# A change to a kernel

A Trainium2 kernel in Tile for eight cores. Each change is traced through the code before it is run; then its result is given, and at the end why.

## The inputs

From the reference program:

~~~python
D_MODEL = 1024
BATCH = 1
SEQ = 1024
DEPTH = 1
MEM_LEN = 256
N_MLSTM_HEADS = 4
MLSTM_HEAD_DIM = 128
MLSTM_WIDTH = N_MLSTM_HEADS * MLSTM_HEAD_DIM
CONV_WIDTH = 4
MLSTM_CHUNK = 128
N_DIFF_HEADS = 4
DIFF_QK_DIM = 64
DIFF_V_DIM = 2 * DIFF_QK_DIM
DIFF_WIDTH = N_DIFF_HEADS * DIFF_V_DIM
Q_BLOCK = 128
N_MEM_HEADS = 4
MEM_HEAD_DIM = 128
MEM_WIDTH = N_MEM_HEADS * MEM_HEAD_DIM
MIX_WIDTH = MLSTM_WIDTH + DIFF_WIDTH + MEM_WIDTH
IN_WIDTHS = (MLSTM_WIDTH, MLSTM_WIDTH, MLSTM_WIDTH,
             2 * N_DIFF_HEADS * DIFF_QK_DIM, 2 * N_DIFF_HEADS * DIFF_QK_DIM, DIFF_WIDTH, DIFF_WIDTH,
             MEM_WIDTH, MEM_WIDTH)
IN_WIDTH = 4608
NORM_EPS = 1e-6
kernel_name = 'hybrid_mlstm_diffattn_memxattn'
_first_inputs = setup_float32
_narrow_inputs = setup_float32
~~~

The reference program's inputs, by name, type and shape, before any split over the cores:

~~~text
x: bfloat16 [1, 1024, 1024]
mem: bfloat16 [1, 256, 1024]
norm_g: bfloat16 [1, 1024]
w_in: bfloat16 [1, 1024, 4608]
conv_w: bfloat16 [1, 4, 512]
conv_b: bfloat16 [1, 512]
wq_m: bfloat16 [1, 4, 128, 128]
wk_m: bfloat16 [1, 4, 128, 128]
wv_m: bfloat16 [1, 4, 128, 128]
w_if: bfloat16 [1, 1536, 8]
b_if: bfloat16 [1, 8]
mnorm_g: bfloat16 [1, 512]
skip_m: bfloat16 [1, 512]
lam_q1: bfloat16 [1, 64]
lam_k1: bfloat16 [1, 64]
lam_q2: bfloat16 [1, 64]
lam_k2: bfloat16 [1, 64]
dnorm_g: bfloat16 [1, 512]
mem_norm_g: bfloat16 [1, 1024]
w_mem_kv: bfloat16 [1, 1024, 1024]
w_out: bfloat16 [1, 1536, 1024]
final_g: bfloat16 [1024]
~~~

## The kernel

This version passes the check below. Parts that the changes do not touch are left out, as marked.

~~~python
from collections import deque
from concourse import mybir, bass
from concourse.libnrt import PhysicalAddress, get_dma_mask_from_physical, logical_to_physical_core_id
from concourse.masks import make_identity
BF = mybir.dt.bfloat16
F32 = mybir.dt.float32
ALU = mybir.AluOpType
ACTF = mybir.ActivationFunctionType
AX = mybir.AxisListType
ENG = mybir.EngineType
GROUPS = [list(range(8))]
NEG = -1.0e30
EPS = 1e-6
HF = (slice(0, 512), slice(512, 1024))
def input_shard_spec():
    return {"x": (None, ("core_a", "core_b", "hbm"), None)}
def bc(ap, shape):
    return ap.to_broadcast(shape)
class Ctx:
    pass
class Banks:
    def __init__(self, nc, ps, wsb, hT, bufs):
        self.bufs = bufs
        self.nc, self.ps, self.wsb, self.hT, self.q = nc, ps, wsb, hT, deque()
    def bank(self, name, shape=(128, 512), dt=F32):
        return self.ps.tile(list(shape), dt, name=name, tag="b", bufs=self.bufs)
    def add(self, cost, fn):
        self.q.append((cost, fn))
    def fill(self, t):
        while self.q and t > 0:
            cost, fn = self.q.popleft()
            fn()
            t -= cost
    def projB(self, i, evac, name):
        for hf in range(2):
            box = []
            def step(k, hf=hf, box=box):
                if k == 0:
                    box.append(self.bank("%s%d" % (name, hf)))
                self.nc.tensor.matmul(box[0][:], self.wsb[:, i, k], self.hT[:, k, HF[hf]], start=(k == 0), stop=(k == 7))
            for k in range(8):
                self.add(0.263, lambda k=k, step=step: step(k))
            self.add(0, lambda hf=hf, box=box: evac(hf, box[0]))
    def projA(self, i, evac, name):
        for g in range(2):
            box = []
            def step(c, k, g=g, box=box):
                if not box:
                    box.append(self.bank("%s%d" % (name, g), (128, 4, 128)))
                t0 = (4 * g + c) * 128
                self.nc.tensor.matmul(box[0][:, c], self.hT[:, k, t0:t0 + 128], self.wsb[:, i, k],
                                      start=(k == 0), stop=(k == 7))
            for c in range(4):
                for k in range(8):
                    self.add(0.066, lambda c=c, k=k, step=step: step(c, k))
            self.add(0, lambda g=g, box=box: evac(g, box[0]))
    def silu2(self, i, th, z, name):
        def evac(h, p):
            self.nc.scalar.activation(out=th[:, HF[h]], in_=p[:], func=ACTF.Tanh, scale=0.5)
            self.nc.vector.scalar_tensor_tensor(out=z[:, HF[h]], in0=th[:, HF[h]], scalar=1.0, in1=p[:],
                                                op0=ALU.add, op1=ALU.mult)
        self.projB(i, evac, name)
def out_x(nc, g):
    g.po = [g.B.bank("po%d" % hf) for hf in range(2)]
    for hf in range(2):
        nc.tensor.matmul(g.po[hf][:], g.ident[:], g.xs[:, HF[hf]], start=True, stop=False)
def out_mm(nc, g, src, r0, w0):
    for r in range(4):
        for hf in range(2):
# ... lines 70 to 78 stand in the diff
    nc.vector.tensor_scalar(ss2[:, 2:3], ss2[:, 0:1], 1.0 / 1024, EPS, ALU.mult, ALU.add)
    nc.scalar.activation(out=junk[:, HF[1]], in_=po[1][:], func=ACTF.Square, accum_out=ss2[:, 1:2])
    nc.scalar.activation(out=ss2[:, 3:4], in_=ss2[:, 1:2], func=ACTF.Sqrt, scale=1.0 / 1024, bias=ss2[:, 2:3])
    nc.vector.tensor_tensor(out=pf[:, HF[1]], in0=po[1][:], in1=fgb[:, HF[1]], op=ALU.mult)
    nc.vector.reciprocal(ss2[:, 4:5], ss2[:, 3:4])
    nc.scalar.activation(out=yo[:, HF[0]], in_=pf[:, HF[0]], func=ACTF.Copy, scale=ss2[:, 4:5])
    nc.vector.tensor_scalar(yo[:, HF[1]], pf[:, HF[1]], ss2[:, 4:5], None, ALU.mult)
def first_proj(nc, g, hook):
    cc, hT4, p0 = g.cc, g.hT4, g.p0
    for c in range(4):
        cc.wait_inc(cc.sems[c], g.inc, acquire=[hT4[:, 2 * c:2 * c + 2]])
    xp = [g.B.bank("p0_ps%d" % hf) for hf in range(2)]
    for k, hf in [(k, hf) for k in range(6) for hf in range(2)] + [(6, 0), (7, 0), (6, 1), (7, 1)]:
        if k == 6 and hf == 0:
            hook()
        nc.tensor.matmul(xp[hf][:], g.wsb[:, 0, k], g.hT[:, k, HF[hf]], start=(k == 0), stop=(k == 7))
    nc.scalar.copy(p0[:, 4:516], xp[0][:])
    nc.scalar.copy(p0[:, 516:1028], xp[1][:])
def mem_setup(nc, g):
    mss, mem, mn, memT, gT_, prmT, B, junk, ident = g.mss, g.mem, g.mn, g.memT, g.gT_, g.prmT, g.B, g.junk, g.ident
    for a in range(2):
        nc.scalar.activation(out=junk[:], in_=mem[:, a], func=ACTF.Square, accum_out=mss[:, a:a + 1])
    nc.vector.memset(g.wg[:], 0.0)
    nc.vector.memset(g.p0[:, 0:4], 0.0)
    nc.vector.tensor_scalar(g.brow[:], bc(g.identf[0:8, 7:8], [8, 512]), 0.5, None, ALU.mult)
    nc.vector.tensor_scalar(mss[:, 0:2], mss[:, 0:2], 1.0 / 1024, EPS, ALU.mult, ALU.add)
    nc.scalar.activation(out=mss[:, 2:4], in_=mss[:, 0:2], func=ACTF.Sqrt)
    nc.scalar.activation(out=g.warm[:, 0:1], in_=g.warm[:, 1:2], func=ACTF.Tanh)
# ... lines 107 to 116 left out
    nc.tensor.transpose(pt_ps[:], g.prm[:], ident[0:8, 0:8])
    nc.scalar.copy(prmT[:], pt_ps[:])
    for j in range(4):
        nc.vector.tensor_scalar(g.diagw[:, j], ident[:], prmT[:, j:j + 1], 0.5, ALU.mult, ALU.mult)
    nc.vector.tensor_scalar(g.mgh[:], prmT[:, 4:6], 0.5, None, ALU.mult)
    for a in range(2):
        nc.vector.tensor_tensor(out=memT[:, :, a * 128:(a + 1) * 128], in0=mps[a][:],
                                in1=bc(gT_[:, 8:16].unsqueeze(2), [128, 8, 128]), op=ALU.mult)
    g.warm_pe(2, B.bank("wpm"))
def kernel(tc, ins, outs):
# ... lines 127 to 133 left out
    with tc.sbuf_pool(name="pool", bufs=1) as pool:
        def sb(shape, dt, name):
            return pool.tile(shape, dt, name=name)
# ... lines 137 to 141 left out
        nc.scalar.dma_start(out=prg[0:8, :], in_=ins["norm_g"][0].rearrange("(k p) -> k p", p=128))
        nc.scalar.dma_start(out=prg[8:16, :], in_=ins["mem_norm_g"][0].rearrange("(k p) -> k p", p=128))
        prm = sb([8, 128], BF, "prm")
        nc.vector.memset(prm[:], 0.0)
# ... lines 146 to 158 stand in the diff
        load_w(0)
        load_w(1)
        wm = sb([128, 3, 128], BF, "wm")
        wif = sb([128, 3, 8], BF, "wif")
        warm = sb([128, 2], F32, "warm")
        nc.vector.memset(warm[:], 1.0)
        nc.scalar.activation(out=warm[:, 0:1], in_=warm[:, 1:2], func=ACTF.Sqrt)
        ident = sb([128, 128], BF, "ident")
        make_identity(nc, ident[:])
        identf = sb([128, 128], F32, "identf")
        nc.gpsimd.tensor_copy(identf[:], ident[:])
        nc.gpsimd.dma_start(out=prm[0:4, :], in_=ins["conv_w"][0][:, bass.ds(hcol, 128)])
        for r, n in ((4, "mnorm_g"), (5, "skip_m"), (6, "dnorm_g"), (7, "conv_b")):
            nc.gpsimd.dma_start(out=prm[r:r + 1, :], in_=ins[n][:, bass.ds(hcol, 128)])
        maskT = sb([128, 128], BF, "maskT")
        nc.vector.memset(maskT[:], 0.0)
        nc.gpsimd.affine_select(out=maskT[:], in_=maskT[:], compare_op=ALU.is_ge, fill=NEG, base=0,
# ... lines 176 to 181 left out
        hT = sb([128, 8, 1024], BF, "hT")
        hT4 = hT[:].rearrange("p k (r t) -> p k r t", t=128)
        prmT = sb([128, 8], F32, "prmT_sb")
        mss = sb([128, 6], F32, "mss")
        memT = sb([128, 8, 256], BF, "memT")
        mn = [sb([128, 1024], BF, "mn%d" % a) for a in range(2)]
        wT = sb([128, 3, 128], BF, "wT")
        wg = sb([128, 2, 16], BF, "wg")
        diagw = sb([128, 4, 128], BF, "diagw")
        brow = sb([8, 512], BF, "brow")
        mgh = sb([128, 2], F32, "mgh")
        p0 = sb([128, 1028], BF, "p0")
        recv = sb([128, 8, 16], F32, "recv")
        ycall = sb([128, 8, 128], BF, "ycall")
        half = (slice(0, 64), slice(64, 128))
        w_out_sb = sb([128, 12, 1024], BF, "w_out_sb")
        fgb = sb([128, 1024], BF, "fgb")
# ... lines 199 to 209 stand in the diff
                nc.scalar.activation(out=junk[:, 0:512], in_=xs[:, 0:512], func=ACTF.Square, accum_out=ssa[:, 0:1])
                nc.vector.scalar_tensor_tensor(out=junk[:, 512:], in0=xs[:, 512:], scalar=1.0, in1=xs[:, 512:],
                                               op0=ALU.mult, op1=ALU.mult, accum_out=ssa[:, 1:2])
                nc.vector.tensor_scalar(ssa[:, 1:2], ssa[:, 1:2], 1.0 / 1024, EPS, ALU.mult, ALU.add)
                nc.scalar.activation(out=ssa[:, 2:3], in_=ssa[:, 0:1], func=ACTF.Sqrt, scale=1.0 / 1024, bias=ssa[:, 1:2])
                nc.vector.reciprocal(ssa[:, 3:4], ssa[:, 2:3])
                wps = B.bank("wps")
                def warm_pe(n, wps):
                    for _ in range(n):
                        nc.tensor.matmul(wps[:], ident[:], xs[:, 0:512], start=True, stop=True)
                for hf in range(2):
                    nc.vector.tensor_scalar(xn[:, HF[hf]], xs[:, HF[hf]], ssa[:, 3:4], None, ALU.mult)
                warm_pe(3, wps)
                pg_ps = B.bank("pg_ps", (128, 16), BF)
                nc.tensor.transpose(pg_ps[:], prg[:], ident[0:16, 0:16])
                nc.scalar.copy(gT_[:], pg_ps[:])
                xT = []
                for c in range(4):
                    p = B.bank("xT%d" % c, (128, 2, 128), BF)
                    for k in range(2):
                        nc.tensor.transpose(p[:, k], xn[:, (2 * c + k) * 128:(2 * c + k + 1) * 128], ident[:])
                    xT.append(p)
                warm_pe(5, wps)
                if True:
                    for c in range(4):
                        sl = slice(2 * c, 2 * c + 2)
                        nc.vector.tensor_tensor(out=mine[:, sl], in0=xT[c][:],
                                                in1=bc(gT_[:, sl].unsqueeze(2), [128, 2, 128]), op=ALU.mult)
                        inc = cc.remote_dma_broadcast_einops(hT4[:, sl], mine[:, sl], remote_sem=cc.sems[c],
                                                             repeat="R p k f -> S p k R f")
                    trig0 = cc.triggers[0]
            def after_bcast(dma):
                tc.add_manual_dep(dma.ins, trig0.ins.name, SYNC_DEP, reason="queue behind gather")
                return dma
            def load_tail(trig):
                ds = [nc.sync.dma_start(out=w_out_sb[:, 4 * i:4 * i + 4], in_=rows(ins["w_out"][0][i * 512:(i + 1) * 512, :], 4))
                      for i in (2, 0, 1)]
                ds.append(nc.sync.dma_start(out=fgb[:], in_=ins["final_g"][:].unsqueeze(0).to_broadcast([128, 1024])))
                for d in ds:
                    tc.add_manual_dep(d.ins, trig.ins.name, SYNC_DEP, reason="queue order")
            for n, v in list(locals().items()):
                setattr(g, n, v)
            def send_y(r):
                cc.remote_dma_broadcast_einops(yall[:], yT[:], remote_sem=cc.sems[r + 4], rearrange="R f S t -> S f R t")
            def mul_yc():
# ... lines 255 to 262 stand in the diff
                    g.B = Banks(nc, g.ps, wsb, hT, 8)
                    mlstm_arm(tc, nc, ins, g, ap)
            with cmp.Else():
                with tc.sbuf_pool(name="dpool", bufs=1) as ap, tc.psum_pool(name="dps", bufs=1) as g.ps:
                    g.B = Banks(nc, g.ps, wsb, hT, 4)
                    diff_arm(tc, nc, ins, g, ap)
            if True:
                for arm in tc.SwitchCoreId([ENG.Pool], n=128):
# ... lines 271 to 274 left out
                    if rank != 0:
                        cc.remote_dma(yy[:, rank], yo[:], remote_sem=cc.sems[7 + rank], pid=pa.pnc, routing_id=pa.rid,
                                      dma_engine_mask=get_dma_mask_from_physical(arm.pa.phys, d))
                    else:
                        cc.wait_entry_barrier(synchronizes=[yy[:]])
                        for r in range(1, 8):
                            n = bin(get_dma_mask_from_physical(phys(r), d)).count("1")
                            cc.wait_inc(cc.sems[7 + r], n, acquire=[yy[:, r]])
        with tc.If(pid == 0):
            nc.scalar.dma_start(out=out[0, 0:128, :], in_=yo[:])
            for r in (1, 2, 3, 4, 5, 6, 7):
                eng = nc.sync if r % 2 else nc.scalar
                eng.dma_start(out=out[0, r * 128:(r + 1) * 128, :], in_=yy[:, r])
def mlstm_arm(tc, nc, ins, g, pool):
    cc = g.cc
    sb = lambda shape, dt, name: pool.tile(shape, dt, name=name)
    ident, identf, maskT, wm, wg, memT, mgh = g.ident, g.identf, g.maskT, g.wm, g.wg, g.memT, g.mgh
    recv, yT, ycall, hT, xm = g.recv, g.yT, g.ycall, g.hT, g.p0
    SC = 128.0 ** -0.5
    B = g.B
    bank, add, fill, mm = B.bank, B.add, B.fill, nc.tensor.matmul
    bsel = sb([128, 8], BF, "bsel")
    nc.sync.dma_start(out=bsel[:], in_=ins["b_if"][:, :].to_broadcast([128, 8]))
    for j, n in enumerate(("wq_m", "wk_m", "wv_m")):
        g.after_bcast(nc.sync.dma_start(out=wm[:, j], in_=ins[n][0][bass.ds(g.head, 1), :, :].rearrange("o d e -> d (o e)")))
    g.after_bcast(nc.sync.dma_start(out=g.wif[:], in_=ins["w_if"][0].rearrange("(j c) g -> c j g", c=512)[bass.ds(g.hcol, 128)]))
    g.after_bcast(g.load_w(3))
# ... lines 302 to 308 stand in the diff
    nc.gpsimd.memset(onesf[:], 1.0)
    zf = sb([128, 128], F32, "zf")
    nc.gpsimd.memset(zf[:], 0.0)
    tri = sb([128, 128], F32, "tri")
    nc.gpsimd.affine_select(out=tri[:], in_=onesf[:], compare_op=ALU.is_ge, fill=0.0, base=0,
                            pattern=[[1, 128]], channel_multiplier=-1)
    selc = sb([40, 8, 128], BF, "selc")
    nM2 = sb([40, 128], BF, "nM2")
    nc.gpsimd.memset(selc[:], 0.0)
    nc.gpsimd.memset(nM2[:], 0.0)
    for r0 in (0, 32):
        nc.gpsimd.tensor_copy(selc[r0:r0 + 8], bc(identf[r0:r0 + 8, r0:r0 + 8].unsqueeze(2), [8, 8, 128]))
# ... lines 321 to 323 left out
    xcv = sb([128, 1024], BF, "xcv")
    thc = sb([128, 1024], BF, "thc")
    gsb = sb([128, 8, 16], F32, "gsb")
    kn = sb([128, 8, 128], BF, "kn")
    va = sb([128, 8, 129], BF, "va")
# ... lines 329 to 338 stand in the diff
    vm = sb([128, 2, 129], BF, "vm")
    nc.gpsimd.memset(vm[:, :, 128:129], 1.0)
    mxn = sb([128, 8], F32, "mxn")
    dgm = sb([128, 8, 128], BF, "dgm")
    pT = sb([128, 2, 1024], BF, "pT")
    ocn = sb([128, 8, 128], BF, "ocn")
    rdc = sb([128, 8], F32, "rdc")
    ycT = sb([128, 8, 128], BF, "ycT")
    warm2 = sb([128, 1], F32, "warm2")
    def q_rows(lhs, rhs, evac, name):
        for h in range(2):
            def go(h=h):
                p = bank("%s%d" % (name, h), (128, 4, 128))
                for c in range(4):
                    mm(p[:, c], lhs(4 * h + c), rhs(4 * h + c), start=True, stop=True)
                evac(h, p)
            add(0.27, go)
    def q_cols(w, src, evac, name):
        for hf in range(2):
            def go(hf=hf):
                p = bank("%s%d" % (name, hf))
                mm(p[:], w, src[:, HF[hf]], start=True, stop=True)
                evac(hf, p)
            add(0.263, go)
    def act_copy(dst, scale=1.0):
        return lambda h, p: nc.scalar.activation(out=dst(h), in_=p[:], func=ACTF.Copy, scale=scale)
    def dve_copy(dst, scale=1.0):
        return lambda h, p: nc.vector.tensor_scalar(dst(h), p[:], scale, None, ALU.mult)
# ... lines 367 to 372 stand in the diff
            cv.append(p)
# ... lines 374 to 438 stand in the diff
        gts = sb([128, 16], F32, "gts")
        R_ = sb([128, 9], F32, "R_")
        nc.vector.memset(R_[:, 0:1], 0.0)
        nc.vector.memset(P_[:, 0:1], 0.0)
        nc.vector.tensor_reduce(out=gts[:], in_=recv[:, 0:4].rearrange("p r f -> p f r"), axis=AX.X, op=ALU.add)
        gt2 = gts[:].rearrange("p (c a) -> p c a", a=2)
        f_ap, i_ap = gt2[:, :, 1], gt2[:, :, 0]
# ... lines 446 to 479 stand in the diff
        nc.vector.tensor_copy(cmx[:], bc(Lm[:, 127:128], [8, 128]))
        fill(0.8)
# ... lines 482 to 494 stand in the diff
        nc.vector.tensor_copy(nM2[0:8, :], nM[:])
        nc.vector.tensor_tensor(out=nM2[32:40, :], in0=nM[:], in1=nM2[0:8, :], op=ALU.subtract)
        E = sb([128, 4, 8], F32, "E")
        Ee = sb([128, 4, 8], F32, "Ee")
        nc.vector.tensor_tensor(out=E[:, 0], in0=u, in1=R_[:, 1:9], op=ALU.subtract)
        nc.vector.tensor_tensor(out=E[:, 1], in0=R_[:, 0:8], in1=R_[:, 1:9], op=ALU.subtract)
# ... lines 501 to 520 stand in the diff
            p = bank("sc_ps%d" % h, (128, 4, 128))
            for c in range(4):
# ... lines 523 to 534 stand in the diff
                nc.vector.tensor_copy(Cf[:, 0], k)
            else:
                nc.vector.scalar_tensor_tensor(out=Cf[:, c], in0=Cf[:, c - 1], scalar=dec[:, c:c + 1], in1=k,
                                               op0=ALU.mult, op1=ALU.add)
            nc.gpsimd.tensor_copy(Cb[:, c], Cf[:, c])
        def w_go(h):
            nc.vector.tensor_tensor(out=W[:, 4 * h:4 * h + 4], in0=scp[h][:], in1=D[:, 4 * h:4 * h + 4], op=ALU.mult)
        def mst_go(a, hf):
            st = bank("mst%d_%d" % (a, hf))
            mm(st[:], kmT[:, a * 128:(a + 1) * 128], qcT[:, HF[hf]], start=True, stop=False)
            mm(st[:], ones_bf[:], dgm[:].rearrange("p c t -> p (c t)")[:, HF[hf]], start=False, stop=True)
            nc.scalar.activation(out=pT[:, a, HF[hf]], in_=st[:], func=ACTF.Exp)
        def av_go(c0):
            cs = range(c0, min(c0 + 3, 8))
            n = len(cs)
            p = bank("oc%d" % c0, (128, 3, 129))
            for c in cs:
                for a in range(2):
# ... lines 553 to 614 stand in the diff
        nc.vector.tensor_scalar(hs[:, 2], hs[:, 0], 1.0 / 128, None, ALU.mult)
        nc.vector.scalar_tensor_tensor(out=hs[:, 3], in0=hs[:, 2], scalar=-1.0, in1=hs[:, 2], op0=ALU.mult, op1=ALU.mult)
        nc.vector.scalar_tensor_tensor(out=hs[:, 3], in0=hs[:, 1], scalar=1.0 / 128, in1=hs[:, 3], op0=ALU.mult, op1=ALU.add)
        nc.vector.tensor_tensor(out=rd[:, 2], in0=s_, in1=s_, op=ALU.mult)
        nc.vector.scalar_tensor_tensor(out=rd[:, 2], in0=rd[:, 2], scalar=0.25, in1=hs[:, 3], op0=ALU.mult, op1=ALU.mult)
        nc.vector.tensor_scalar(rd[:, 2], rd[:, 2], 0.0, EPS, ALU.max, ALU.add)
        nc.scalar.activation(out=rd[:, 3], in_=rd[:, 2], func=ACTF.Sqrt)
# ... lines 622 to 630 stand in the diff
            nc.vector.tensor_scalar(yn[:, c], ht[:, c], hs[:, 2, c:c + 1], rd[:, 5, c:c + 1], ALU.subtract, ALU.mult)
            nc.scalar.activation(out=yn[:, 4 + c], in_=ht[:, 4 + c], func=ACTF.Identity, scale=rd[:, 5, 4 + c:5 + c],
# ... lines 633 to 645 stand in the diff
def diff_arm(tc, nc, ins, g, pool):
    cc = g.cc
    sb = lambda shape, dt, name: pool.tile(shape, dt, name=name)
    ident, p0, yT, ycall, half = g.ident, g.p0, g.yT, g.ycall, g.half
    B = g.B
    bank, add, fill, mm = B.bank, B.add, B.fill, nc.tensor.matmul
    lv = sb([128, 4, 64], BF, "lv")
    for j, n in enumerate(("lam_q1", "lam_k1", "lam_q2", "lam_k2")):
# ... lines 654 to 659 stand in the diff
    lm = sb([128, 4], F32, "lm")
    dg = sb([128, 1], F32, "dg")
    mask = sb([128, 128], BF, "mask")
    nc.gpsimd.memset(mask[:], 0.0)
    nc.gpsimd.affine_select(out=mask[:], in_=mask[:], compare_op=ALU.is_ge, fill=NEG, base=0,
# ... lines 665 to 667 left out
    va = sb([128, 8, 128], BF, "vda")
    kT = sb([128, 1024], BF, "kTd")
    on = sb([128, 8, 128], BF, "on")
    nmx = sb([128, 8, 2], F32, "nmx")
    ls = sb([128, 8, 2], F32, "ls")
    rl = sb([128, 8, 2], F32, "rl")
# ... lines 674 to 680 stand in the diff
        nc.scalar.activation(out=P[j][:, m, 0:n], in_=src, func=ACTF.Exp, bias=nmx[:, j, m:m + 1], accum_out=ls[:, j, m:m + 1])
    def S(j):
        t = slice(4 + j * 128, 4 + (j + 1) * 128)
        n = (j + 1) * 128
        P[j] = pool.tile([128, 2, 1024], BF, name="P%d" % j, tag="P", bufs=3)
        tile_ = None
        for m in range(2):
# ... lines 688 to 693 left out
            for g0 in range(0, n, 512):
                g1 = min(g0 + 512, n)
                mm(dst[:, g0:g1], p0[h, t], kT[h, g0:g1], start=True, stop=(g1 < n))
            mm(dst[:, n - 128:n], ident[:], mask[:], start=False, stop=True)
            if j >= 4:
                nc.vector.tensor_reduce(out=nmx[:, j, m:m + 1], in_=dst[:, 0:n], axis=AX.X, op=ALU.max, negate=True)
                exp_go(j, m, dst[:, 0:n], n)
        if j < 4:
            nc.vector.tensor_reduce(out=nmx[:, j], in_=tile_[:, :, 0:n], axis=AX.X, op=ALU.max, negate=True)
            for m in range(2):
                exp_go(j, m, tile_[:, m, 0:n], n)
    def C(j):
# ... lines 706 to 708 left out
        nc.gpsimd.tensor_scalar(dcs[j][:], ident[:], cf[:, j:j + 1], 1.0, ALU.mult, ALU.mult)
# ... lines 710 to 732 left out
    def Y2(j0, j1):
        op = bank("op%d" % j0, (128, 4, 128), BF)
        for j in range(j0, j1):
            nc.tensor.transpose(op[:, j - j0], on[:, j], ident[:])
        nc.vector.scalar_tensor_tensor(out=yT[:, j0:j1], in0=op[:, 0:j1 - j0], scalar=dg[:],
                                       in1=zd[:, j0 * 128:j1 * 128].rearrange("p (c t) -> p c t", t=128),
                                       op0=ALU.mult, op1=ALU.mult)
    def send_zc():
        cc.remote_dma_broadcast_einops(ycall[:], zc[:].rearrange("p (c t) -> p c t", t=128), remote_sem=cc.sems[5],
                                       rearrange="R f S t -> S f R t")
    with tc.manual_schedule(engines={ENG.PE, ENG.Activation, ENG.DVE, ENG.Pool}):
        nc.scalar.activation(out=g.warm[:, 0:1], in_=g.warm[:, 1:2], func=ACTF.Tanh)
        pt_ps = bank("prmT", (128, 8), BF)
        nc.tensor.transpose(pt_ps[:], g.prm[:], ident[0:8, 0:8])
        nc.scalar.copy(g.prmT[:], pt_ps[:])
        cc.wait_inc(cc.sems[4], 8, acquire=[g.recv[:]])
        first_proj(nc, g, lambda: None)
        def k_ev(h, p):
            if h:
                nc.vector.tensor_scalar(kT[:, HF[h]], p[:], 0.125, None, ALU.mult)
            else:
                nc.scalar.activation(out=kT[:, HF[h]], in_=p[:], func=ACTF.Copy, scale=0.125)
        B.projB(1, k_ev, "k_ps")
        fill(100)
        for j in range(2):
            nc.vector.tensor_tensor(out=lp[:, j], in0=lv[:, 2 * j], in1=lv[:, 2 * j + 1], op=ALU.mult)
        nc.vector.tensor_reduce(out=lm[:, 0:2], in_=lp[:], axis=AX.X, op=ALU.add)
        nc.scalar.activation(out=lm[:, 0:2], in_=lm[:, 0:2], func=ACTF.Exp)
        nc.vector.tensor_scalar(lm[:, 2:3], lm[:, 1:2], lm[:, 0:1], -0.2, ALU.subtract, ALU.add)
        nc.vector.tensor_scalar(dg[:], g.prmT[:, 6:7], 0.5 * 0.8, None, ALU.mult)
# ... lines 763 to 770 stand in the diff
            if 0 <= j - 1 < 8:
                C(j - 1)
            fill(FA[j])
            if 0 <= j - 2 < 8:
                T(j - 2)
            fill(FA[j])
            if 0 <= j - 3 < 8:
                A(j - 3)
            if j == 8:
                fill(100)
# ... lines 781 to 784 left out
            elif j > 8:
# ... lines 786 to 788 left out
        nc.scalar.activation(out=dj[:, 0:1], in_=lm[:, 0:1], func=ACTF.Sqrt)
        out_x(nc, g)
        g.mul_yc()
        out_mm(nc, g, g.yc, 0, 8)
        g.wait_y()
        out_mm(nc, g, g.yall, 4, 4)
        out_final(nc, g)
~~~

## The check

Each version is built for the chip and then run in the instruction-level simulator with its race detector on. The run must end, and the outputs must be finite and agree with the reference within bounds. A version can fail by a data race, a semaphore race, a deadlock, NaN or inf, wrong values, a read of memory that it has not written, or a refusal by the build. The simulator fills memory that was never written with NaN and refuses most reads of bytes that still belong to an earlier tile. Tile gives a tile its slot at its first write; tiles of one tag take their slots in the order in which the code first writes them, while other ready work may be reordered; a deadlock over slots is found when the kernel is built. The race detector takes semaphore waits and drains, with what follows from them, as order. Queue order serves between TensorE's matmuls and transposes, except in the row-tile case below; on another engine it does not order a compute instruction's write after an earlier compute instruction's read, whatever the distance. It also counts as data races, when nothing orders them, two engines on one PSUM bank and 32-partition quadrant, reads included; two matmuls from different row tiles of one tiling mode into one bank and quadrant; and two Pool instructions in which different Q7 cores both read or both write the same 16 partitions, the cores being counted from each operand's start partition. A wait on an engine's compute instruction covers its earlier compute instructions. Most reads of SBUF or PSUM bytes last written under another tensor's name are refused, padding included.

## Change 1, to the kernel above

~~~diff
--- before.py
+++ after.py
@@ -70,9 +70,10 @@
             nc.tensor.matmul(g.po[hf][:], src[:, r0 + r], g.w_out_sb[:, w0 + r, HF[hf]], start=False, stop=False)
 def out_final(nc, g):
     po, fgb, junk, yo = g.po, g.fgb, g.junk, g.yo
+    nc.vector.tensor_tensor(out=g.ym[:], in0=g.yall[:, 0:4], in1=g.zall[:, 4:8], op=ALU.mult)
     for hf in range(2):
         for r in range(4):
-            nc.tensor.matmul(po[hf][:], g.yall[:, r], g.w_out_sb[:, r, HF[hf]], start=False, stop=(r == 3))
+            nc.tensor.matmul(po[hf][:], g.ym[:, r], g.w_out_sb[:, r, HF[hf]], start=False, stop=(r == 3))
     ss2, pf = g.ss2, g.pf
     nc.scalar.activation(out=junk[:, HF[0]], in_=po[0][:], func=ACTF.Square, accum_out=ss2[:, 0:1])
     nc.vector.tensor_tensor(out=pf[:, HF[0]], in0=po[0][:], in1=fgb[:, HF[0]], op=ALU.mult)
@@ -146,13 +147,15 @@
         role = pid // 4
         head = pid % 4
         hcol = head * 128
-        wsb = sb([128, 5, 8, 128], BF, "wsb")
+        wsb = sb([128, 6, 8, 128], BF, "wsb")
         w_in = ins["w_in"][0]
         def load_w(i):
             if i == 3:
                 off = hcol + (1 - role) * 512 + 3072
             elif i == 4:
                 off = hcol + 4096
+            elif i == 5:
+                off = hcol + 1024
             else:
                 off = hcol + role * 1536 + 512 * i
             return nc.sync.dma_start(out=wsb[:, i], in_=rows(w_in[:, bass.ds(off, 128)], 8))
@@ -199,11 +202,13 @@
         yT = sb([128, 8, 128], BF, "yT")
         yall = sb([128, 8, 128], BF, "yall")
         yc = sb([128, 4, 128], BF, "yc")
+        zall = sb([128, 8, 128], BF, "zall")
+        ym = sb([128, 4, 128], BF, "ym")
         yo = sb([128, 1024], BF, "yo")
         ss2 = sb([128, 6], F32, "ss2")
         pf = sb([128, 1024], F32, "pf")
         yy = sb([128, 8, 1024], BF, "yy")
-        with tc.collective(replica_groups=GROUPS, shared_outs=[hT[:], recv[:], ycall[:], yall[:], yy[:]], sems=15) as cc:
+        with tc.collective(replica_groups=GROUPS, shared_outs=[hT[:], recv[:], ycall[:], yall[:], zall[:], yy[:]], sems=16) as cc:
             g.cc = cc
             with tc.psum_pool(name="ps", bufs=1) as ps, tc.manual_schedule(engines={ENG.PE, ENG.Activation, ENG.DVE}):
                 B = Banks(nc, ps, wsb, hT, 6)
@@ -255,8 +260,13 @@
                 cc.wait_inc(cc.sems[5], 16, acquire=[ycall[:]])
                 nc.gpsimd.tensor_tensor(out=yc[:], in0=ycall[:, 0:4], in1=ycall[:, 4:8], op=ALU.mult)
             def wait_y():
+                cc.wait_inc(cc.sems[15], 8, acquire=[zall[:, 4:8]])
                 cc.wait_inc(cc.sems[6], 8, acquire=[yall[:, 4:8]])
                 cc.wait_inc(cc.sems[7], 8, acquire=[yall[:, 0:4]])
+            def send_z(z):
+                cc.remote_dma_broadcast_einops(zall[:], z[:].rearrange("p (c t) -> p c t", t=128), remote_sem=cc.sems[15],
+                                               rearrange="R f S t -> S f R t")
+            g.send_z = send_z
             g.send_y, g.wait_y, g.mul_yc = send_y, wait_y, mul_yc
             with tc.If(pid < 4) as cmp:
                 with tc.sbuf_pool(name="mpool", bufs=1) as ap, tc.psum_pool(name="mps", bufs=1) as g.ps:
@@ -302,7 +312,6 @@
     wkv = sb([128, 2, 8, 128], BF, "wkv")
     for j in range(2):
         g.after_bcast(nc.sync.dma_start(out=wkv[:, j], in_=g.rows(ins["w_mem_kv"][0][:, bass.ds(g.hcol + 512 * j, 128)], 8)))
-    g.after_bcast(g.load_w(2))
     ones_bf = sb([128, 128], BF, "ones_bf")
     nc.gpsimd.memset(ones_bf[:], 1.0)
     onesf = sb([128, 128], F32, "onesf")
@@ -329,10 +338,7 @@
     nc.gpsimd.memset(va[:, :, 128:129], 1.0)
     qT = sb([128, 1024], BF, "qT")
     kT = sb([128, 1024], BF, "kT")
-    scb = sb([128, 8, 128], BF, "scb")
     tho = sb([128, 8, 128], BF, "tho")
-    thz = sb([128, 1024], BF, "thz")
-    zm = sb([128, 1024], BF, "zm")
     sx = sb([128, 1024], BF, "sx")
     qcT = sb([128, 1024], BF, "qcT")
     kmT = sb([128, 256], BF, "kmT")
@@ -367,6 +373,7 @@
     with tc.manual_schedule(engines={ENG.PE, ENG.Activation, ENG.DVE, ENG.Pool}):
         mem_setup(nc, g)
         first_proj(nc, g, lambda: None)
+        wT_ps = bank("wT_ps", (128, 3, 128), BF)
         cv = []
         for hf in range(2):
             p = bank("cv%d" % hf)
@@ -374,65 +381,59 @@
             mm(p[:], g.prm[:], g.brow[:], start=True, stop=False)
             for j in range(4):
                 mm(p[:], g.diagw[:, j], xm[:, 1 + j + hf * 512:1 + j + hf * 512 + 512], start=False, stop=(j == 3))
-        wT_ps = bank("wT_ps", (128, 3, 128), BF)
-        for j in range(3):
-            nc.tensor.transpose(wT_ps[:, j], wm[:, j], ident[:])
-        nc.vector.tensor_copy(g.wT[:], wT_ps[:])
+            if hf == 0:
+                for j in range(3):
+                    nc.tensor.transpose(wT_ps[:, j], wm[:, j], ident[:])
+                nc.vector.tensor_copy(g.wT[:], wT_ps[:])
+        B.projA(1, lambda h, p: nc.scalar.activation(out=tho[:, 4 * h:4 * h + 4], in_=p[:], func=ACTF.Tanh, scale=0.5), "om_ps")
+        wg_ps = bank("wg_ps", (128, 2, 8))
+        mm(wg_ps[:, 0], g.wT[:, 0], g.wif[:, 0], start=True, stop=False)
+        mm(wg_ps[:, 0], g.wT[:, 1], g.wif[:, 1], start=False, stop=True)
+        mm(wg_ps[:, 1], g.wT[:, 2], g.wif[:, 2], start=True, stop=True)
         for hf in range(2):
             nc.scalar.activation(out=thc[:, HF[hf]], in_=cv[hf][:], func=ACTF.Tanh)
             nc.vector.scalar_tensor_tensor(out=xcv[:, HF[hf]], in0=thc[:, HF[hf]], scalar=1.0, in1=cv[hf][:],
                                            op0=ALU.add, op1=ALU.mult)
-        B.projA(1, lambda h, p: nc.scalar.activation(out=tho[:, 4 * h:4 * h + 4], in_=p[:], func=ACTF.Tanh, scale=0.5), "om_ps")
-        fill(0.4)
-        wg_ps = bank("wg_ps", (128, 2, 8))
-        mm(wg_ps[:, 0], g.wT[:, 0], g.wif[:, 0], start=True, stop=False)
-        mm(wg_ps[:, 0], g.wT[:, 1], g.wif[:, 1], start=False, stop=True)
-        mm(wg_ps[:, 1], g.wT[:, 2], g.wif[:, 2], start=True, stop=True)
-        nc.scalar.copy(wg[:, :, 0:8].rearrange("p j (s a) -> p j a s", a=2), wg_ps[:].rearrange("p j (a s) -> p j a s", a=2))
-        om_rest = list(B.q)
-        B.q.clear()
-        B.projB(3, act_copy(lambda h: qcT[:, HF[h]], SC), "qc_ps")
-        fill(1.0)
+            if hf == 0:
+                nc.scalar.copy(wg[:, :, 0:8].rearrange("p j (s a) -> p j a s", a=2), wg_ps[:].rearrange("p j (a s) -> p j a s", a=2))
+        fill(0.5)
         gp = bank("gp", (128, 8, 16))
         for c in range(8):
+            if c == 4:
+                fill(0.3)
             mm(gp[:, c], xm[:, 4 + c * 128:132 + c * 128], wg[:, 1], start=True, stop=False)
-            fill(0.05 if c == 3 else 0)
             mm(gp[:, c], xcv[:, c * 128:(c + 1) * 128], wg[:, 0], start=False, stop=True)
         nc.vector.tensor_tensor(out=gsb[:].rearrange("p s (c a) -> p c s a", a=2), in0=gp[:].rearrange("p c (s a) -> p c s a", a=2),
                                 in1=bc(bsend[:].unsqueeze(1), [128, 8, 8, 2]), op=ALU.add)
         cc.remote_dma_broadcast_einops(recv[:], gsb[:], remote_sem=cc.sems[4], rearrange="R p S f -> S p R f")
         g.load_tail(cc.triggers[-1])
-        qc_rest = list(B.q)
+        om_rest = list(B.q)
         B.q.clear()
-        def km_go():
-            p = bank("km_ps", (128, 256))
-            for k in range(8):
-                mm(p[:], wkv[:, 0, k], memT[:, k], start=(k == 0), stop=(k == 7))
-            nc.scalar.copy(kmT[:], p[:])
+        q_rows(lambda c: xm[:, 4 + c * 128:132 + c * 128], lambda c: wm[:, 2], dve_copy(lambda h: va[:, 4 * h:4 * h + 4, 0:128]), "v_ps")
+        q_rows(lambda c: xcv[:, c * 128:(c + 1) * 128], lambda c: wm[:, 1], act_copy(lambda h: kn[:, 4 * h:4 * h + 4], SC), "k_ps")
+        q_cols(wm[:, 0], xcv, act_copy(lambda h: qT[:, HF[h]]), "q_ps")
+        q_cols(wm[:, 1], xcv, dve_copy(lambda h: kT[:, HF[h]], SC), "kT_ps")
+        fill(100)
+        km_ps = bank("km_ps", (128, 256))
+        for k in range(8):
+            mm(km_ps[:], wkv[:, 0, k], memT[:, k], start=(k == 0), stop=(k == 7))
+        B.projB(3, act_copy(lambda h: qcT[:, HF[h]], SC), "qc_ps")
+        B.q.extend(om_rest)
         def vm_go(a):
             p = bank("vm_ps%d" % a, (128, 128))
             for k in range(8):
                 mm(p[:], memT[:, k, a * 128:(a + 1) * 128], wkv[:, 1, k], start=(k == 0), stop=(k == 7))
             nc.scalar.copy(vm[:, a, 0:128], p[:])
-        def ms_go(i):
-            p = bank("ms_ps%d" % i, (128, 2, 256))
+        msp = {}
+        def ms_mm(i):
+            p = msp[i] = bank("ms_ps%d" % i, (128, 2, 256))
             for c in range(2):
                 t0 = (i * 2 + c) * 128
                 mm(p[:, c], qcT[:, t0:t0 + 128], kmT[:], start=True, stop=True)
-            nc.vector.tensor_reduce(out=mxn[:, i * 2:i * 2 + 2], in_=p[:], axis=AX.X, op=ALU.max, negate=True)
+        def ms_red(i):
+            nc.vector.tensor_reduce(out=mxn[:, i * 2:i * 2 + 2], in_=msp[i][:], axis=AX.X, op=ALU.max, negate=True)
             for c in range(2):
                 nc.gpsimd.tensor_scalar(dgm[:, 2 * i + c], ident[:], mxn[:, 2 * i + c:2 * i + c + 1], 1.0, ALU.mult, ALU.mult)
-        def zm_ev(h, p):
-            nc.scalar.activation(out=thz[:, HF[h]], in_=p[:], func=ACTF.Tanh, scale=0.5)
-            nc.vector.scalar_tensor_tensor(out=zm[:, HF[h]], in0=thz[:, HF[h]], scalar=1.0, in1=p[:], op0=ALU.add, op1=ALU.mult)
-        q_rows(lambda c: xm[:, 4 + c * 128:132 + c * 128], lambda c: wm[:, 2], dve_copy(lambda h: va[:, 4 * h:4 * h + 4, 0:128]), "v_ps")
-        q_rows(lambda c: xcv[:, c * 128:(c + 1) * 128], lambda c: wm[:, 1], act_copy(lambda h: kn[:, 4 * h:4 * h + 4], SC), "k_ps")
-        n1 = 0
-        while qc_rest[n1][0]:
-            n1 += 1
-        B.q.extend(qc_rest[:n1 + 1])
-        add(1.1, km_go)
-        fill(100)
         cc.wait_inc(cc.sems[4], 8, acquire=[recv[:]])
         gw = sb([128, 10, 8], F32, "gw")
         fa, fe, fl_, lf, P_, F_, u = (gw[:, i] for i in range(7))
@@ -446,34 +447,20 @@
         nc.vector.scalar_tensor_tensor(out=fa, in0=f_ap, scalar=-1.0, in1=f_ap, op0=ALU.mult, op1=ALU.max)
         nc.scalar.activation(out=fe, in_=fa, func=ACTF.Exp, scale=-1.0)
         nc.scalar.activation(out=fl_, in_=fe, func=ACTF.Ln, bias=1.0)
-        nc.scalar.activation(out=warm2[:], in_=fe[:, 0:1], func=ACTF.Exp)
-        ms_go(0)
-        ms_go(1)
-        kTp = [None, None]
-        q_cols(wm[:, 0], xcv, act_copy(lambda h: qT[:, HF[h]]), "q_ps")
-        q_cols(wm[:, 1], xcv, lambda h, p: kTp.__setitem__(h, p), "kT_ps")
-        fill(100)
-        def kT_ev(h):
-            nc.vector.tensor_scalar(kT[:, HF[h]], kTp[h][:], SC, None, ALU.mult)
-        B.q.extend(qc_rest[n1 + 1:])
-        B.projB(2, zm_ev, "zm_ps")
-        for a in range(2):
-            add(0.53, lambda a=a: vm_go(a))
-        B.q.extend(om_rest)
-        fill(1.3)
+        nc.vector.tensor_copy(kmT[:], km_ps[:])
+        fill(2.1)
         nc.vector.scalar_tensor_tensor(out=lf, in0=f_ap, scalar=0.0, in1=fl_, op0=ALU.min, op1=ALU.subtract)
         nc.vector.tensor_tensor_scan(out=P_[:, 1:8], data0=onesf[:, 0:7], data1=lf[:, 0:7], initial=0.0,
                                      op0=ALU.mult, op1=ALU.add)
         F_ps = bank("F_ps", (128, 8))[:]
         mm(F_ps, tri[:], lf, start=True, stop=False)
         mm(F_ps, onesf[:], P_, start=False, stop=True)
-        kT_ev(0)
+        nc.scalar.activation(out=warm2[:], in_=fe[:, 0:1], func=ACTF.Exp)
         nc.vector.tensor_tensor(out=u, in0=i_ap, in1=F_ps, op=ALU.subtract)
         nc.vector.tensor_copy(F_, F_ps)
-        fill(0.8)
+        fill(0.5)
         uT_ps = bank("uT_ps", (8, 128))
         nc.tensor.transpose(uT_ps[:], u, identf[:])
-        kT_ev(1)
         Lm = sb([8, 128], F32, "Lm")
         nc.vector.tensor_tensor_scan(out=Lm[:], data0=zf[0:8, :], data1=uT_ps[:], initial=0.0, op0=ALU.max, op1=ALU.max)
         cmx = sb([8, 128], F32, "cmx")
@@ -482,13 +469,12 @@
         cm_ps = bank("cm_ps", (128, 8))
         mm(cm_ps[:], cmx[:], identf[0:8, 0:8], start=True, stop=True)
         nc.vector.tensor_tensor_scan(out=R_[:, 1:9], data0=zf[:, 0:8], data1=cm_ps[:], initial=0.0, op0=ALU.max, op1=ALU.max)
-        fill(0.35)
+        mbs = [bank("mb%d" % h, (128, 4, 128)) for h in range(2)]
+        mm(mbs[0][:], ident[:], bc(maskT[:].unsqueeze(1), [128, 4, 128]), start=True, stop=False)
         rc_ps = bank("rc_ps", (8, 1))
         mm(rc_ps[:], R_[0:1, 0:8], onesf[0:1, 0:1], start=True, stop=True)
         nM = sb([8, 128], F32, "nM")
-        mbs = [bank("mb%d" % h, (128, 4, 128)) for h in range(2)]
-        for h in range(2):
-            mm(mbs[h][:], ident[:], bc(maskT[:].unsqueeze(1), [128, 4, 128]), start=True, stop=False)
+        mm(mbs[1][:], ident[:], bc(maskT[:].unsqueeze(1), [128, 4, 128]), start=True, stop=False)
         rc_sb = sb([8, 1], F32, "rc_sb")
         nc.vector.tensor_copy(rc_sb[:], rc_ps[:])
         nc.vector.tensor_scalar(nM[:], Lm[:], rc_sb[:], -1.0, ALU.max, ALU.mult)
@@ -501,20 +487,21 @@
         D = sb([128, 8, 128], BF, "D")
         W = sb([128, 8, 128], BF, "W")
         vw = sb([128, 8, 129], BF, "vw")
+        Gb = sb([128, 7, 128], BF, "Gb")
+        qs = sb([128, 7, 128], BF, "qs")
+        fill(0.6)
         nMt_ps = bank("nMt_ps", (128, 8))
         nc.tensor.transpose(nMt_ps[:], nM[:], identf[0:8, 0:8])
         for c in range(8):
             mm(mbs[c // 4][:, c % 4], selc[:, c], nM2[:], start=False, stop=(c % 4 == 3))
-        nc.vector.tensor_tensor(out=E[:, 2], in0=nMt_ps[:], in1=R_[:, 0:8], op=ALU.add)
         nc.vector.tensor_tensor(out=E[:, 3], in0=nMt_ps[:], in1=F_, op=ALU.subtract)
-        wR, dec, gT, floor = (Ee[:, i] for i in range(4))
-        nc.scalar.activation(out=Ee[:], in_=E[:], func=ACTF.Exp)
+        wR, dec, floor = Ee[:, 0], Ee[:, 1], Ee[:, 3]
+        nc.scalar.activation(out=Ee[:, 0:2], in_=E[:, 0:2], func=ACTF.Exp)
         for c in range(8):
             nc.scalar.activation(out=D[:, c], in_=mbs[c // 4][:, c % 4], func=ACTF.Exp, bias=u[:, c:c + 1])
-        ms_go(2)
-        for c in range(4):
+        for c in range(3):
             nc.vector.tensor_scalar(vw[:, c], va[:, c], wR[:, c:c + 1], None, ALU.mult)
-        for c in range(4, 7):
+        for c in range(3, 7):
             nc.gpsimd.tensor_scalar(vw[:, c], va[:, c], wR[:, c:c + 1], 1.0, ALU.mult, ALU.mult)
         scp = []
         for h in range(2):
@@ -523,12 +510,14 @@
                 t = slice((4 * h + c) * 128, (4 * h + c + 1) * 128)
                 mm(p[:, c], kT[:, t], qT[:, t], start=True, stop=True)
             scp.append(p)
+        ms_mm(0)
         Cf = sb([128, 7, 129], F32, "Cf")
         Cb = sb([128, 7, 129], BF, "Cb")
-        kvp = [bank("kvp%d" % i, (128, 3, 129)) for i in range(3)]
-        def kv(lo, hi):
-            for c in range(lo, hi):
-                mm(kvp[c // 3][:, c % 3], kn[:, c], vw[:, c], start=True, stop=True)
+        kvp = [None] * 3
+        def kv(i):
+            kvp[i] = bank("kvp%d" % i, (128, 3, 129))
+            for c in range(3 * i, min(3 * i + 3, 7)):
+                mm(kvp[i][:, c % 3], kn[:, c], vw[:, c], start=True, stop=True)
         def cf(c):
             k = kvp[c // 3][:, c % 3]
             if c == 0:
@@ -553,62 +542,62 @@
                     mm(p[:, c - c0], pT[:, a, c * 128:(c + 1) * 128], vm[:, a], start=(a == 0), stop=(a == 1))
             nc.vector.reciprocal(rdc[:, c0:c0 + n], p[:, 0:n, 128])
             for c in cs:
-                nc.scalar.activation(out=ocn[:, c], in_=p[:, c - c0, 0:128], func=ACTF.Copy, scale=rdc[:, c:c + 1])
+                if c % 2:
+                    nc.vector.tensor_scalar(ocn[:, c], p[:, c - c0, 0:128], rdc[:, c:c + 1], None, ALU.mult)
+                else:
+                    nc.scalar.activation(out=ocn[:, c], in_=p[:, c - c0, 0:128], func=ACTF.Copy, scale=rdc[:, c:c + 1])
         def oct_go():
             p = bank("ocT", (128, 8, 128), BF)
             for c in range(8):
                 nc.tensor.transpose(p[:, c], ocn[:, c], ident[:])
             nc.scalar.activation(out=ycT[:], in_=p[:], func=ACTF.Copy, scale=0.5)
             cc.remote_dma_broadcast_einops(ycall[:], ycT[:], remote_sem=cc.sems[5], rearrange="R f S t -> S f R t")
-        kv(0, 3)
-        ms_go(3)
-        fill(0.5)
+        fill(0.3)
+        kv(0)
+        ms_red(0)
         for c in range(3):
             cf(c)
+        gb = [bank("gb%d" % h, (128, 4, 128)) for h in range(2)]
+        for c in range(1, 8):
+            mm(gb[c // 4][:, c % 4], selc[:, c], nM2[:], start=True, stop=True)
+            nc.scalar.activation(out=Gb[:, c - 1], in_=gb[c // 4][:, c % 4], func=ACTF.Exp, bias=R_[:, c:c + 1])
+        nc.scalar.activation(out=Ee[:, 3], in_=E[:, 3], func=ACTF.Exp)
+        kv(1)
+        kv(2)
         w_go(0)
-        fill(0.5)
-        kv(3, 7)
         for c in range(3, 7):
             cf(c)
         w_go(1)
-        rest = list(B.q)
-        B.q.clear()
-        for hf in range(2):
-            for a in range(2):
-                add(0.53, lambda a=a, hf=hf: mst_go(a, hf))
-        B.q.extend(rest)
         fill(100)
-        for c0 in (0, 3, 6):
-            add(0.4, lambda c0=c0: av_go(c0))
-        add(0.6, oct_go)
-        nc.gpsimd.tensor_scalar(sx[:], xcv[:], mgh[:, 1:2], 1.0, ALU.mult, ALU.mult)
-        nd = sb([128, 8, 129], F32, "nd")
+        nc.vector.tensor_tensor(out=qs[:], in0=qT[:].rearrange("p (c t) -> p c t", t=128)[:, 1:8], in1=Gb[:], op=ALU.mult)
+        for i in range(1, 4):
+            ms_mm(i)
+            ms_red(i)
         ht = sb([128, 8, 128], F32, "ht")
         hs = sb([128, 4, 8], F32, "hs")
         hj = sb([128, 128], F32, "hj")
+        rd = sb([128, 6, 8], F32, "rd")
+        dn = sb([128, 8], F32, "dn")
         for c0 in (0, 3, 6):
             cs = range(c0, min(c0 + 3, 8))
             n = len(cs)
             np_ = bank("np%d" % c0, (128, 3, 129))
-            ip_ = bank("ip%d" % c0, (128, 3, 129))
             for c in cs:
-                mm(np_[:, c - c0], W[:, c], va[:, c], start=True, stop=True)
+                mm(np_[:, c - c0], W[:, c], va[:, c], start=True, stop=(c == 0))
+                if c:
+                    mm(np_[:, c - c0], qs[:, c - 1], Cb[:, c - 1], start=False, stop=True)
             for c in cs:
-                if c:
-                    mm(ip_[:, c - c0], qT[:, c * 128:(c + 1) * 128], Cb[:, c - 1], start=True, stop=True)
-            nc.scalar.copy(nd[:, c0:c0 + n], np_[:, 0:n])
-            fill(1.2)
-            for c in cs:
-                if c:
-                    nc.vector.scalar_tensor_tensor(out=nd[:, c], in0=ip_[:, c - c0], scalar=gT[:, c:c + 1], in1=nd[:, c],
-                                                   op0=ALU.mult, op1=ALU.add)
-                nc.vector.scalar_tensor_tensor(out=ht[:, c], in0=tho[:, c], scalar=1.0, in1=nd[:, c, 0:128],
+                nc.vector.scalar_tensor_tensor(out=ht[:, c], in0=tho[:, c], scalar=1.0, in1=np_[:, c - c0, 0:128],
                                                op0=ALU.add, op1=ALU.mult, accum_out=hs[:, 0, c:c + 1])
                 nc.scalar.activation(out=hj[:], in_=ht[:, c], func=ACTF.Square, accum_out=hs[:, 1, c:c + 1])
-        fill(100)
+            nc.vector.tensor_copy(dn[:, c0:c0 + n], np_[:, 0:n, 128])
+            mst_go(*((0, 0), None, None, (1, 0), None, None, (0, 1))[c0])
+        mst_go(1, 1)
+        nc.gpsimd.tensor_scalar(sx[:], xcv[:], mgh[:, 1:2], 1.0, ALU.mult, ALU.mult)
+        for a in range(2):
+            vm_go(a)
         nc.scalar.activation(out=warm2[:], in_=g.mss[:, 0:1], func=ACTF.Sqrt)
-        rd = sb([128, 6, 8], F32, "rd")
-        nc.vector.scalar_tensor_tensor(out=rd[:, 0], in0=nd[:, :, 128], scalar=-1.0, in1=nd[:, :, 128], op0=ALU.mult, op1=ALU.max)
+        nc.vector.scalar_tensor_tensor(out=rd[:, 0], in0=dn[:], scalar=-1.0, in1=dn[:], op0=ALU.mult, op1=ALU.max)
         nc.vector.tensor_tensor(out=rd[:, 0], in0=rd[:, 0], in1=floor, op=ALU.max)
         nc.vector.reciprocal(rd[:, 1], rd[:, 0])
         s_ = rd[:, 1]
@@ -622,9 +611,9 @@
         nc.vector.reciprocal(rd[:, 4], rd[:, 3])
         nc.vector.scalar_tensor_tensor(out=rd[:, 5], in0=rd[:, 4], scalar=0.5, in1=s_, op0=ALU.mult, op1=ALU.mult)
         nc.vector.scalar_tensor_tensor(out=hs[:, 3], in0=hs[:, 2], scalar=-1.0, in1=rd[:, 5], op0=ALU.mult, op1=ALU.mult)
-        out_x(nc, g)
-        g.mul_yc()
-        out_mm(nc, g, g.yc, 0, 8)
+        for c0 in (0, 3, 6):
+            av_go(c0)
+        oct_go()
         yn = sb([128, 8, 128], BF, "yn")
         yp = [bank("yp%d" % h, (128, 4, 128), BF) for h in range(2)]
         for c in range(4):
@@ -633,13 +622,13 @@
                                  bias=hs[:, 3, 4 + c:5 + c])
         for c in range(8):
             nc.tensor.transpose(yp[c // 4][:, c % 4], yn[:, c], ident[:])
-        t1 = sb([128, 1024], BF, "t1")
-        yTf = yT[:].rearrange("p c t -> p (c t)")
         for hf in range(2):
-            nc.vector.scalar_tensor_tensor(out=t1[:, HF[hf]], in0=yp[hf][:].rearrange("p c t -> p (c t)"), scalar=mgh[:, 0:1],
-                                           in1=sx[:, HF[hf]], op0=ALU.mult, op1=ALU.add)
-            nc.vector.tensor_tensor(out=yTf[:, HF[hf]], in0=t1[:, HF[hf]], in1=zm[:, HF[hf]], op=ALU.mult)
+            nc.vector.scalar_tensor_tensor(out=yT[:, 4 * hf:4 * hf + 4], in0=yp[hf][:], scalar=mgh[:, 0:1],
+                                           in1=sx[:, HF[hf]].rearrange("p (c t) -> p c t", t=128), op0=ALU.mult, op1=ALU.add)
         g.send_y(3)
+        out_x(nc, g)
+        g.mul_yc()
+        out_mm(nc, g, g.yc, 0, 8)
         g.wait_y()
         out_mm(nc, g, g.yall, 4, 4)
         out_final(nc, g)
@@ -654,6 +643,7 @@
         nc.sync.dma_start(out=lv[:, j], in_=ins[n][:, :].to_broadcast([128, 64]))
     g.after_bcast(g.load_w(2))
     g.after_bcast(g.load_w(4))
+    g.after_bcast(g.load_w(5))
     g.after_bcast(g.load_w(3))
     g.load_tail(g.trig0)
     lp = sb([128, 2, 64], F32, "lp")
@@ -674,7 +664,7 @@
     cf = sb([128, 8], F32, "cf")
     oss = sb([128, 4, 8], F32, "oss")
     dj = sb([128, 128], F32, "dj")
-    thz, zd, thc, zc = (sb([128, 1024], BF, n) for n in ("thz", "zd", "thc", "zc"))
+    thz, zd, thc, zc, thm, zmd = (sb([128, 1024], BF, n) for n in ("thz", "zd", "thc", "zc", "thm", "zmd"))
     nlam = lm[:, 2:3]
     P, dcs, pdTs, os_, ops = {}, {}, {}, {}, {}
     def exp_go(j, m, src, n):
@@ -763,8 +753,10 @@
         B.projA(2, lambda h, p: nc.scalar.copy(va[:, 4 * h:4 * h + 4, 0:128], p[:]), "v_ps")
         B.silu2(4, thc, zc, "zc_ps")
         add(0, send_zc)
+        B.silu2(5, thm, zmd, "zm_ps")
+        add(0, lambda: g.send_z(zmd))
         B.silu2(3, thz, zd, "zd_ps")
-        FA = (1.5, 1.5, 1.5, 0.7, 0.7, 0.7, 0.5, 0.5, 0.5, 0, 0, 0, 0)
+        FA = (1.5, 1.5, 1.5, 1.1, 1.1, 1.1, 0.8, 0.8, 0.5, 0, 0, 0, 0)
         for j in range(12):
             if j < 8:
                 S(j)
~~~

### Trace

1. Hunks in order.
- `out_final`: DVE writes `ym` from `yall[:, 0:4]` and `zall[:, 4:8]`; PE reads `ym`.
- `wsb` grows from 5 to 6 weights; `load_w(5)` has offset `hcol + 1024`.
- New `zall`, `ym`; `shared_outs` gains `zall`; 16 semaphores.
- `wait_y` waits `sems[15]` for 8; `send_z` added.
- mLSTM arm: `load_w(2)`, `scb`, `thz`, `zm`, `t1`, `nd` go.
- mLSTM arm: order of `wT_ps`, `wg_ps`, om, qc, km and ms work changes, with new fill amounts.
- `kT` is evacuated at once; `E[:, 2]` and `gT` are replaced by `Gb`, `qs`, banks `gb0`, `gb1`.
- The inter-chunk product accumulates in `np_`; `dn` holds the denominators; mst, vm, av and oct work moves.
- `send_y(3)` carries y without z and precedes `out_x`.
- Diff arm: `load_w(5)`, `thm`, `zmd`, `silu2(5)`, `send_z`, new `FA`.

2. Does the moved z mean the same thing? The old mLSTM call was `load_w(2)` with role 0: `hcol + 0 + 1024`. The new case 5 gives `hcol + 1024` on core 4+h, whose `head = pid % 4` is h. `silu2` computes (tanh(p/2)+1)*p, as `zm_ev` did. Sender R lands in slot R ("R f S t -> S f R t"), so `yall[:, h]` meets `zall[:, 4 + h]`. Heads agree.

3. Semaphore 15: is the index free, and is the count right? The final gather uses `cc.sems[7 + rank]`, ranks 1 to 7, hence 8 to 14; the sends use up to 7. With `sems=16` the last is 15. Four senders must give 8, that is 2 each; `sems[6]` and `sems[7]` also get 8 from four senders, and `sems[5]` 16 from eight. One increment source and one wait per core: no other increment can meet it. Sending from one arm only is the form of `recv` on `sems[4]`.

4. Who writes `zall[:, 4:8]` before the read? Four remote sends, acquired by `acquire=[zall[:, 4:8]]`, ahead of `out_final` in both arms. `zall[:, 0:4]` is never written and never read. `ym` is [128, 4, 128], fully written, then read by PE. `ym` and `zall` exist before the `setattr` loop; `send_z` is defined after it, but `g.send_z = send_z` is set by hand.

5. Could the cores wait on each other? A diff core waits on `sems[4]` early, then sends zc, z and y before its final waits. An mLSTM core waits on `recv` after its own gate send; `oct_go` and `send_y(3)` precede `mul_yc` and `wait_y`. Every send precedes the waits that need peers, so no cycle appears.

6. mLSTM slots (8 banks), counting tiles still to be accessed. After `xp`: cv0, then `wT_ps` (first write after cv0's), then cv1; 3 live. `wg_ps` makes 3 after `wT_ps` is copied. `fill(0.5)` runs 8 steps of 0.066; om_ps0 and gp are live. `fill(0.3)` runs 5 more, so 13 of the 32 steps of om_ps0 are done, and it stays open through `om_rest`. The v, k, q, kT tiles come and go one by one.

7. qc progress: `fill(2.1)` runs 8 steps (2.104), leaving the evac. F_ps: live om_ps0, qc0, F_ps. `fill(0.5)` pops the evac and 2 steps of qc1. The retained `fill(0.8)` runs 4 (0.789 after three leaves 0.011). Total 6. `fill(0.6)` runs 2, leaving 0.074, then the evac and two om steps. Question: does `ms_mm(0)` read an unwritten `qcT`? Both halves are evacuated by then, and `kmT` is written by `nc.vector.tensor_copy(kmT[:], km_ps[:])`.

8. Peak slots: om_ps0, mb0, mb1, then nMt_ps or rc_ps and qc1: at most 5. Later om_ps0, sc0, sc1, ms0, kvp0: 5. Then om_ps0, sc0, sc1, gb0, gb1: 5; then kvp1 and kvp2 in place of gb: 5. `fill(100)` ends om. The tail has ms, np, mst, vm, oc, ocT, then yp0, yp1, then po0, po1. Never 8; no slot deadlock.

9. Is `Gb` right? `selc[:, c]` against `nM2` broadcasts row c of nM (high plus low part) to 128 partitions. `bias=R_[:, c:c + 1]` adds the R that the old `E[:, 2]` column c used. `R_` is equal over partitions because `cm_ps` comes from `cmx`, a broadcast of `Lm[:, 127:128]`. `qs[:, c - 1]` pairs qT chunk c with `Gb[:, c - 1]`, c from 1 to 7, and `Cb[:, c - 1]`. The weight of column t moves from output row t to the stationary column t: same product, with bf16 rounding of `qs` only.

10. Accumulation in `np_`: c=0 is one matmul, start and stop. c=1: W with start, then qs without. As the Trainium skill's PSUM page has it, the first flag clears the whole bank's bits, but c=0 is already complete; c=1's columns then have the bit set and add. c=7 in the last tile is the same. For `gb`, each matmul is a lone start/stop and column 0 of gb0 is unused. ACT reads of gb beside PE writes are in one tensor, so Tile orders them.

11. `av_go` now reads one bank from both DVE and ACT without a data dependency. Is that a bank race? The Trainium skill's PSUM page says read against read collides. Tile's bank tracker, however, serializes same-bank accesses of two engines within a tensor; both read tile `p`. Closed by that.

12. Remaining reads. `E[:, 2]` is never written, but only `E[:, 0:2]` and `E[:, 3]` are exponentiated, and `floor` is `Ee[:, 3]`. `dn` is filled for 3, 3, 2 columns. The tuple at c0 = 0, 3, 6 gives (0,0), (1,0), (0,1), with `mst_go(1, 1)` after; all of `pT` is written before `av_go`. `vm_go` also precedes `av_go`. `dgm` is complete after i = 3. `tho` is complete at `fill(100)`. `kv(2)` covers c=6 only.

13. Operands: `ht` takes one PSUM input (`np_`), `yT` one (`yp`). GpSimd ops read `sx`, `ident`, `va`, `Cf` inputs in SBUF, none in PSUM. `yT` slices are [128, 4, 128] against a rearranged `sx`. Removed names `zm`, `thz`, `scb`, `nd`, `t1`, `yTf` have no printed use left in the mLSTM arm.

14. Diff slots (4): the queue holds one open bank at a time, as silu steps are sequential. Filling now lasts to j = 8, and `fill(100)` there drains it. Before, with 12.6 of queued cost and 2(1.5·3+0.7·3) = 13.2 of fill by j = 5, an open bank already met the j ≥ 4 form of S. The allocations in T and A are left out; the printed pattern is unchanged. `zd` is ready before any Y2 after j = 8, if Y2 is called then; that line is left out.

15. Space: `wsb` +2 KiB, `zall` 2, `ym` 1, diff arm +4; the mLSTM arm shrinks. Growth is small.

16. Forecast: no fault was met. The riskiest new access is the read of `zall[:, 4:8]` in `out_final`, closed by `cc.wait_inc(cc.sems[15], 8, acquire=[zall[:, 4:8]])`. Some doubt remains over the unseen diff-arm bank lines. The version should pass.

Verdict before the run: it passes the check (chance of passing: 81 in 100).

### Result

The version passed the check.

## Why change 1 passed

A near version was refused by the build:

~~~text
ValueError: I-779 (InstTensorScalarPtr): ins[0], tensor 'oc0_771', is in PSUM, which the Pool engine (nc.gpsimd) cannot read or write, and the compiler refuses it. Issue this instruction on nc.vector or nc.scalar, or give it a tensor in SBUF
~~~

From that version to this one:

~~~diff
--- before.py
+++ after.py
@@ -543,10 +543,13 @@
             nc.vector.reciprocal(rdc[:, c0:c0 + n], p[:, 0:n, 128])
             for c in cs:
-                nc.gpsimd.tensor_scalar(ocn[:, c], p[:, c - c0, 0:128], rdc[:, c:c + 1], 0.5, ALU.mult, ALU.mult)
+                if c % 2:
+                    nc.vector.tensor_scalar(ocn[:, c], p[:, c - c0, 0:128], rdc[:, c:c + 1], None, ALU.mult)
+                else:
+                    nc.scalar.activation(out=ocn[:, c], in_=p[:, c - c0, 0:128], func=ACTF.Copy, scale=rdc[:, c:c + 1])
         def oct_go():
             p = bank("ocT", (128, 8, 128), BF)
             for c in range(8):
                 nc.tensor.transpose(p[:, c], ocn[:, c], ident[:])
-            nc.gpsimd.tensor_copy(ycT[:], p[:])
+            nc.scalar.activation(out=ycT[:], in_=p[:], func=ACTF.Copy, scale=0.5)
             cc.remote_dma_broadcast_einops(ycall[:], ycT[:], remote_sem=cc.sems[5], rearrange="R f S t -> S f R t")
         fill(0.3)
~~~

The easiest place to break was the choice of engines in `av_go` and `oct_go`, which drain PSUM banks. `p = bank("oc%d" % c0, (128, 3, 129))` lives in PSUM. The near version read it with `nc.gpsimd.tensor_scalar(ocn[:, c], p[:, c - c0, 0:128], ...)`. The build refused I-779 because `ins[0]`, tensor `oc0_771`, is in PSUM, which Pool cannot read or write. The deciding rule comes from that message, and the Trainium skill's PSUM page agrees.

Here odd `c` goes to `nc.vector.tensor_scalar`, even `c` to `nc.scalar.activation`, and each takes one PSUM input. The near version's `nc.gpsimd.tensor_copy(ycT[:], p[:])` read bank `ocT` by Pool too. It would likely have been refused next (not run). Here `nc.scalar.activation(out=ycT[:], in_=p[:], func=ACTF.Copy, scale=0.5)` stands there.

The factor 0.5 also moves: the near version applied it in each `ocn` write, this one once in `ycT`. The split puts DVE and ACT on one bank. Tile keeps two engines on one bank of a tensor apart, and the run reported no bank race.

On a chip. No chip run of this version is shown, and a pass in the simulator leaves that open.

The trace in hindsight. The forecast was right. Step 13 decided it, with "none in PSUM", though its list is inexact; step 11 closed the bank sharing.

Step 13, "GpSimd ops read `sx`": that instruction writes `sx` and reads `xcv`.

Step 5, "A diff core waits on `sems[4]` early": `wait_inc` here only declares the count and holds no engine; later accesses of `recv` wait. Its "Every send precedes the waits that need peers" is false too: on an mLSTM core `oct_go` and `send_y(3)` come after the read of `recv`, which needs the peers' gates. No cycle arises there, because each mLSTM core sends its own gates before that read.

Step 9, "bf16 rounding of `qs` only": `Gb` is a BF tile as well, where the old `gT` was F32, so the weight is rounded before the product is.

Step 14, "Filling now lasts to j = 8": queued cost is 4.224 + 3·4.208 = 16.848, or 64 steps of 0.066 and 48 of 0.263. `fill` runs whole steps until its amount is used up, so j = 0 takes 46 of the 64, j = 1 the other 18 and 8 of the 48, j = 2 takes 12, j = 3 and j = 4 take 10 each, and j = 5 the last 8. By the printed fills the queue empties in j = 5 and `fill(100)` finds nothing.

Step 14 also rested on left-out lines of T and A and on the left-out calls of Y2. The pass settles that doubt for the simulator, and that no slot deadlock arises.

To carry over. When a change moves the evacuation of a matmul or transpose bank between engines, check the memory of each operand: a Pool instruction with a PSUM operand is refused, so a bank must be drained by VectorE or ScalarE.
